# A change to a kernel

A Trainium2 kernel in raw Bass for eight cores. Each change is traced through the code before it is run; then its result is given, and at the end why.

## The inputs

From the reference program:

~~~python
D_MODEL = 1024
BATCH = 8
SEQ = 2048
DEPTH = 2
N_A_LAYERS = DEPTH // 2
N_B_LAYERS = DEPTH - N_A_LAYERS
EPS = 1e-5
SSM_EXPAND = 2
SSM_INNER = SSM_EXPAND * D_MODEL
SSM_HEAD_DIM = 64
SSM_HEADS = SSM_INNER // SSM_HEAD_DIM
SSM_GROUPS = 8
SSM_STATE = 128
SSM_CONV = 4
SSM_CHUNK = 256
SSM_CONV_DIM = SSM_INNER + 2 * SSM_GROUPS * SSM_STATE
SSM_PROJ = 2 * SSM_INNER + 2 * SSM_GROUPS * SSM_STATE + SSM_HEADS
ATT_HEAD_DIM = 64
ATT_Q_HEADS = D_MODEL // ATT_HEAD_DIM
ATT_KV_HEADS = 4
ATT_GROUP = ATT_Q_HEADS // ATT_KV_HEADS
WINDOW = 128
ROPE_THETA = 10000.0
FFN_DIM = 2816
FFN_CONV = 3
kernel_name = "yoco_mamba2_swa_sink_convffn"
def setup_inputs(seed: int = 0) -> dict:
    key = jax.random.key(seed)
    ks = jax.random.split(key, 32)
    qkv_dim = ATT_KV_HEADS * ATT_HEAD_DIM
    q_dim = ATT_Q_HEADS * ATT_HEAD_DIM
    x = jax.random.normal(ks[0], (BATCH, SEQ, D_MODEL), jnp.float32)
    positions = (jnp.arange(SEQ, dtype=jnp.int32)[None, :]
                 + jax.random.randint(ks[1], (BATCH, 1), 0, 4096, dtype=jnp.int32))
    dt0 = jnp.exp(jax.random.uniform(ks[6], (N_A_LAYERS, SSM_HEADS), jnp.float32,
                                     minval=math.log(1e-3), maxval=math.log(1e-1)))
    return {
        "x": x,
        "positions": positions,
        "a_norm": _gain(ks[2], (N_A_LAYERS, D_MODEL)),
        "a_in_proj": _dense(ks[3], (N_A_LAYERS, D_MODEL, SSM_PROJ), D_MODEL),
        "a_conv_w": jax.random.normal(ks[4], (N_A_LAYERS, SSM_CONV, SSM_CONV_DIM), jnp.float32) * (SSM_CONV ** -0.5),
        "a_conv_b": _small(ks[5], (N_A_LAYERS, SSM_CONV_DIM)),
        "a_dt_bias": dt0 + jnp.log(-jnp.expm1(-dt0)),
        "a_A_log": jnp.log(jax.random.uniform(ks[7], (N_A_LAYERS, SSM_HEADS), jnp.float32, minval=1.0, maxval=16.0)),
        "a_D": 1.0 + 0.1 * jax.random.normal(ks[8], (N_A_LAYERS, SSM_HEADS), jnp.float32),
        "a_gnorm": _gain(ks[9], (N_A_LAYERS, SSM_INNER)),
        "a_out_proj": _dense(ks[10], (N_A_LAYERS, SSM_INNER, D_MODEL), SSM_INNER),
        "kv_norm": _gain(ks[11], (D_MODEL,)),
        "w_kv": _dense(ks[12], (D_MODEL, 2 * qkv_dim), D_MODEL),
        "b_kv": _small(ks[13], (2 * qkv_dim,)),
        "k_norm": _gain(ks[14], (ATT_HEAD_DIM,)),
        "b_norm": _gain(ks[15], (N_B_LAYERS, D_MODEL)),
        "w_q": _dense(ks[16], (N_B_LAYERS, D_MODEL, q_dim), D_MODEL),
        "b_q": _small(ks[17], (N_B_LAYERS, q_dim)),
        "q_norm": _gain(ks[18], (N_B_LAYERS, ATT_HEAD_DIM)),
        "sinks": jax.random.normal(ks[19], (N_B_LAYERS, ATT_Q_HEADS), jnp.float32),
        "w_o": _dense(ks[20], (N_B_LAYERS, q_dim, D_MODEL), q_dim),
        "b_o": _small(ks[21], (N_B_LAYERS, D_MODEL)),
        "f_norm": _gain(ks[22], (DEPTH, D_MODEL)),
        "f_w_in": _dense(ks[23], (DEPTH, D_MODEL, 2 * FFN_DIM), D_MODEL),
        "f_conv_w": jax.random.normal(ks[24], (DEPTH, FFN_CONV, FFN_DIM), jnp.float32) * (FFN_CONV ** -0.5),
        "f_conv_b": _small(ks[25], (DEPTH, FFN_DIM)),
        "f_w_down": _dense(ks[26], (DEPTH, FFN_DIM, D_MODEL), FFN_DIM),
    }
~~~

## The kernel

This version passes the check below. Parts that the changes do not touch are left out, as marked.

~~~python
import math
from contextlib import ExitStack
import numpy as np
import ml_dtypes
import concourse.bass as bass
import concourse.mybir as mybir
from concourse.bass_utils import run_bass_kernel_spmd
F32 = mybir.dt.float32
BF16 = mybir.dt.bfloat16
I32 = mybir.dt.int32
AF = mybir.ActivationFunctionType
OP = mybir.AluOpType
DT_SIZE = {F32: 4, BF16: 2, I32: 4}
T = 2048
D = 1024
TB = 512
NBLK = T // TB
EPS = 1e-5
SSM_INNER = 2048
NHEAD = 32
FFN = 2816
NFC = FFN // 128
SAME_ENGINE_SYNC = True
SLOT = 16 * 128
M_TILES = [("dt",)] + [("in", g, k) for g in range(8) for k in range(3)] + [("outp", oc) for oc in range(8)]
F_GATE = {}
F_VAL = {}
_FIN = []
for _j in range(0, 4, 2):
    _FIN.append((("g", _j), ("g", _j + 1)))
for _j in range(NFC - 4):
    _FIN.append((("v", _j), ("g", _j + 4)))
for _j in range(NFC - 4, NFC, 2):
    _FIN.append((("v", _j), ("v", _j + 1)))
for _n, _pair in enumerate(_FIN):
    for _k, (_kind, _j) in enumerate(_pair):
        (F_GATE if _kind == "g" else F_VAL)[_j] = (("fin", _n), 8 * _k)
def _ffn_tiles(l):
    return [("fin", l, n) for n in range(NFC)] + [("fdn", l, n) for n in range(11)]
F_TILES = (_ffn_tiles(0) + [("wk",), ("wv",)] + [("wq", n) for n in range(4)] + [("wo", n) for n in range(4)] + _ffn_tiles(1))
NTILE = len(M_TILES) + len(F_TILES)
def _cst_layout():
    lay = {}
    off = 0
    def add(name, n):
        nonlocal off
        lay[name] = (off, n)
        off += n
    for nm in ["a_norm", "f_norm0", "f_norm1", "kv_norm", "b_norm"]:
# ... lines 50 to 71 left out
CST, NCST = _cst_layout()
CM = {"ident": (0, 128), "ones": (128, 128), "bd64": (256, 128), "perm": (384, 128),
      "mcur": (512, 128), "mprev": (640, 128), "m3": (768, 32), "um": (800, 512), "negp": (1312, 4096)}
NCM = 1312 + 4096
CF = {"identf": (0, 128), "sel127": (128, 128)}
NCF = 256
def _fm(v, nch):
    return np.ascontiguousarray(np.asarray(v, np.float32).reshape(nch, 128).T)
def _host_consts(inp):
    cst = np.zeros((128, NCST), np.float32)
    def put(name, arr):
        o, n = CST[name]
        cst[:, o:o + n] = np.asarray(arr, np.float32).reshape(128, n)
# ... lines 85 to 94 left out
    v[:96] = np.tile(inp["a_dt_bias"][0], 3)
    put("dtb3", v)
    v = np.zeros(128, np.float32)
    v[:96] = np.tile(inp["a_A_log"][0], 3)
# ... lines 99 to 116 left out
    half = 32
    inv_freq = (np.float32(10000.0) ** (-np.arange(half, dtype=np.float32) / np.float32(half))).astype(np.float32)
    put("invf", inv_freq[p % 32])
    put("sgn", np.where((p % 64) < 32, -1.0, 1.0))
# ... lines 121 to 127 left out
    put("bv", np.tile(inp["b_kv"][256:512][None, :], (128, 1)))
# ... lines 129 to 139 left out
    mprev = np.where(kk > qq, 0.0, -30000.0)
    cm[:, 512:640] = mcur
    cm[:, 640:768] = mprev
    o3 = CM["m3"][0]
    on = CM["negp"][0]
    ou = CM["um"][0]
    for h in range(32):
        for grp in range(3):
            cm[32 * grp + h, o3 + h] = 1.0
            cm[32 * grp + h, on + h * 128:on + (h + 1) * 128] = -1.0
    ue = (-54, -18, 18, 54)
    ve = (34, -2, -38, -74)
    for r in range(32):
        for q in range(4):
            cm[96 + r, ou + 4 * r + q:ou + 512:128] = 2.0 ** ue[q]
            cm[96 + r, on + 4 * r + q:on + 4096:128] = -(2.0 ** ve[q])
        for l in range(4 * r):
            cm[96 + r, on + l:on + 4096:128] = -(2.0 ** 70)
    cmb = cm.astype(ml_dtypes.bfloat16)
    cf = np.zeros((128, NCF), np.float32)
    cf[:, 0:128] = np.eye(128)
    cf[127, 128:256] = 1.0
    return cst, cmb, cf
class Op:
    __slots__ = ("eng", "fn", "deps", "signal", "count", "semkey", "inc", "idx", "grp")
class Builder:
    ENGS = ["pe", "act", "dve", "pool", "sp"]
    def __init__(self):
        self.nc = bass.Bass("TRN2", target_bir_lowering=False, dynamic_dma_scratch_size=4096)
        self.ops = {e: [] for e in self.ENGS}
        self.all_ops = []
        self.recs = {}
        self.dma_count = {}
        self.stack = ExitStack()
        self.rowbytes = {}
    def sb(self, name, shape, dt):
        name = "sb_" + name
        t = self.stack.enter_context(self.nc.sbuf_tensor(name, list(shape), dt))
        self.rowbytes[name] = int(np.prod(shape[1:])) * DT_SIZE[dt]
        return t
    def psum(self, name, shape, dt):
        name = "ps_" + name
        t = self.stack.enter_context(self.nc.psum_tensor(name, list(shape), dt))
        self.rowbytes[name] = int(np.prod(shape[1:])) * DT_SIZE[dt]
        return t
    def rect(self, ap):
        name = ap.tensor.name
        if name not in self.rowbytes:
            return None
        rb = self.rowbytes[name]
        esz = DT_SIZE[ap.dtype]
        offb = int(ap.offset) * esz
        p0 = offb // rb
        b0 = offb % rb
        dims = ap.ap
        npart = dims[0][1]
        ext = 0
        for st, n in dims[1:]:
            ext += (n - 1) * abs(st)
        b1 = b0 + (ext + 1) * esz
        ivs = None
        if name.startswith("ps_"):
            b0 = (b0 // 2048) * 2048
            b1 = ((b1 + 2047) // 2048) * 2048
        else:
            fd = [(abs(st), n) for st, n in dims[1:] if n > 1]
            if all(st > 0 for st, n in fd):
                if not fd:
                    ivs = ((b0, b0 + esz),)
                elif fd[-1][0] == 1:
                    cnt = 1
                    for st, n in fd[:-1]:
                        cnt *= n
                    if cnt <= 64:
                        starts = [0]
                        for st, n in fd[:-1]:
                            starts = [s0 + k * st for s0 in starts for k in range(n)]
                        run = fd[-1][1] * esz
                        raw = sorted((b0 + s0 * esz, b0 + s0 * esz + run) for s0 in starts)
                        merged = [list(raw[0])]
                        for lo_, hi_ in raw[1:]:
                            if lo_ <= merged[-1][1]:
                                merged[-1][1] = max(merged[-1][1], hi_)
                            else:
                                merged.append([lo_, hi_])
                        ivs = tuple((a, b_) for a, b_ in merged)
        return (name, p0, p0 + npart, b0, b1, ivs)
    @staticmethod
    def _ivs_overlap(a, b):
        i = j = 0
        while i < len(a) and j < len(b):
            if a[i][0] < b[j][1] and b[j][0] < a[i][1]:
                return True
            if a[i][1] <= b[j][1]:
                i += 1
            else:
                j += 1
        return False
    def _deps_for(self, op, reads, writes):
        deps = set()
        for is_w, aps in ((False, reads), (True, writes)):
            for ap in aps:
                r = self.rect(ap)
                if r is None:
                    continue
                name, p0, p1, b0, b1, ivs = r
                is_ps = name.startswith("ps_")
                lst = self.recs.setdefault(name, [])
                keep = []
                for rec in lst:
                    ov = not (rec[1] <= p0 or p1 <= rec[0] or rec[3] <= b0 or b1 <= rec[2])
                    if ov and ivs is not None and rec[6] is not None:
                        ov = self._ivs_overlap(ivs, rec[6])
                    if ov and (is_w or rec[4] or (is_ps and rec[5].eng != op.eng)) and rec[5] is not op:
                        deps.add(rec[5])
                    box_in = p0 <= rec[0] and rec[1] <= p1 and b0 <= rec[2] and rec[3] <= b1
                    if is_ps:
                        covered = is_w and box_in
                    else:
                        covered = is_w and box_in and ivs is not None and (len(ivs) == 1 or ivs == rec[6])
                    same_read = (not is_w) and (not rec[4]) and rec[5].eng == op.eng and rec[5].semkey == op.semkey \
                        and rec[0] == p0 and rec[1] == p1 and rec[2] == b0 and rec[3] == b1 and rec[6] == ivs
                    if not covered and not same_read:
                        keep.append(rec)
                keep.append([p0, p1, b0, b1, is_w, op, ivs])
                self.recs[name] = keep
        return deps
    def add(self, eng, fn, reads, writes, dma_sem=None):
        op = Op()
        op.eng = eng
        op.fn = fn
        op.signal = dma_sem is not None
        op.semkey = dma_sem if dma_sem is not None else eng
        op.inc = 16 if dma_sem is not None else 1
        op.count = None
        op.grp = None
        op.idx = len(self.all_ops)
        deps = self._deps_for(op, [a for a in reads if a is not None], [a for a in writes if a is not None])
        op.deps = []
        for d in deps:
            if d.semkey == eng and dma_sem is None and d.inc == 1:
                if eng == "pe" or not SAME_ENGINE_SYNC:
                    continue
            op.deps.append(d)
            d.signal = True
        self.ops[eng].append(op)
        self.all_ops.append(op)
        return op
    def mm(self, out, lhsT, rhs, start=True, stop=True):
        return self.add("pe", lambda e: e.matmul(out, lhsT, rhs, start=start, stop=stop),
                        [lhsT, rhs] + ([] if start else [out]), [out])
    def tr(self, out, in_, ident):
        return self.add("pe", lambda e: e.transpose(out, in_, ident), [in_, ident], [out])
    def act(self, out, in_, func, bias=None, scale=1.0):
        rd = [in_]
        kw = {}
        if bias is not None:
            kw["bias"] = bias
            if not isinstance(bias, (int, float)):
                rd.append(bias)
        if not isinstance(scale, (int, float)):
            rd.append(scale)
        kw["scale"] = scale
        return self.add("act", lambda e: e.activation(out, in_, func, **kw), rd, [out])
    def tt(self, out, in0, in1, op, eng="dve"):
        return self.add(eng, lambda e: e.tensor_tensor(out, in0, in1, op), [in0, in1], [out])
    def ts(self, out, in0, s1, s2, op0, op1=None, eng="dve"):
        rd = [in0] + [s for s in (s1, s2) if s is not None and not isinstance(s, (int, float))]
        if op1 is None:
            return self.add(eng, lambda e: e.tensor_scalar(out, in0, s1, None, op0), rd, [out])
        return self.add(eng, lambda e: e.tensor_scalar(out, in0, s1, s2, op0, op1), rd, [out])
    def stt(self, out, in0, scalar, in1, op0, op1):
        rd = [in0, in1] + ([] if isinstance(scalar, (int, float)) else [scalar])
        return self.add("dve", lambda e: e.scalar_tensor_tensor(out, in0, scalar, in1, op0, op1), rd, [out])
    def copy(self, out, in_, eng="dve"):
        return self.add(eng, lambda e: e.tensor_copy(out, in_), [in_], [out])
    def memset(self, ap, val, eng="dve"):
        return self.add(eng, lambda e: e.memset(ap, val), [], [ap])
    def dma(self, queue, out, in_, sem):
        return self.add(queue, lambda e: e.dma_start(out=out, in_=in_), [in_], [out], dma_sem=sem)
    def emit(self, final_waits):
        nc = self.nc
        cnt = {}
        for op in self.all_ops:
            if op.signal:
                cnt[op.semkey] = cnt.get(op.semkey, 0) + op.inc
                op.count = cnt[op.semkey]
        semkeys = sorted(cnt.keys())
        sems = {k: self.stack.enter_context(nc.semaphore("s_" + k)) for k in semkeys}
        self.nsems = len(sems)
        block = self.stack.enter_context(nc.Block())
        stats = {}
        def run(eng, e):
            waited = {}
            nw = 0
            for op in self.ops[eng]:
                need = {}
                for d in op.deps:
                    dc = (d.grp or d).count
                    if need.get(d.semkey, 0) < dc:
                        need[d.semkey] = dc
                for k, v in need.items():
                    if waited.get(k, 0) < v:
                        e.wait_ge(sems[k], v)
                        waited[k] = v
                        nw += 1
                ins = op.fn(e)
                if op.signal:
                    ins.then_inc(sems[op.semkey], op.inc)
            if eng == "sp":
                for k in final_waits:
                    if k in cnt:
                        e.wait_ge(sems[k], cnt[k])
            stats[eng] = (len(self.ops[eng]), nw)
        @block.tensor
        def _(e):
            run("pe", e)
        @block.scalar
        def _(e):
            run("act", e)
        @block.vector
        def _(e):
            run("dve", e)
        @block.gpsimd
        def _(e):
            run("pool", e)
        @block.sync
        def _(e):
            run("sp", e)
        self.stats = stats
class Flow:
    def __init__(self):
        self.q = []
        self.now = 0
    def later(self, n, fn):
        h = [self.now + n, fn, False]
        self.q.append(h)
        return h
    def _go(self, h):
        h[2] = True
        h[1]()
    def tick(self):
        self.now += 1
        while True:
            due = [h for h in self.q if not h[2] and h[0] <= self.now]
            if not due:
                break
            self._go(due[0])
        self.q = [h for h in self.q if not h[2]]
    def ensure(self, h):
        while h is not None and not h[2]:
            for x in self.q:
                if not x[2]:
                    self._go(x)
                    break
        self.q = [x for x in self.q if not x[2]]
    def drain(self):
        while self.q:
            self.ensure(self.q[-1])
    def run(self, steps):
        for _, f in steps:
            f()
            self.tick()
        self.drain()
class Ring:
    def __init__(self, K, name, nslot, w32, w16, written):
        self.K = K
        self.name = name
        self.nslot = nslot
        self.w32, self.w16, self.written = w32, w16, written
        self.buf = K.sb("ring_" + name, [128, nslot, SLOT], BF16)
        self.plan = []
        self.pos = {}
        self.issued = 0
        self.freed = set()
        self.low = 0
    def add(self, key, tile, first):
        self.pos[key] = len(self.plan)
        self.plan.append((key, tile, first))
    def upto(self, i):
        while self.issued <= min(i, len(self.plan) - 1):
            j = self.issued
            _, tile, first = self.plan[j]
            slot = j % self.nslot
            if first:
                self.K.dma("pool", self.buf[:, slot, :], self.w32[tile], f"{self.name}c{slot}")
            else:
                o = self.K.dma("sp", self.buf[:, slot, :], self.w16[tile], f"{self.name}{slot}")
                o.deps.append(self.written[tile])
            self.issued += 1
    def get(self, key):
        self.upto(self.low + self.nslot - 1)
        j = self.pos[key]
        _, tile, first = self.plan[j]
        slot = j % self.nslot
        assert j < self.issued and j >= self.low
        if first and tile not in self.written:
            self.written[tile] = self.K.dma("sp", self.w16[tile], self.buf[:, slot, :], f"{self.name}w{slot}")
            self.written[tile].signal = True
        return self.buf[:, slot, :]
    def free(self, key):
        self.freed.add(self.pos[key])
        while self.low in self.freed:
            self.low += 1
        self.upto(self.low + self.nslot - 1)
class Banks:
    def __init__(self, ids):
        self.ids = ids
        self.n = 0
    def __call__(self):
        self.n += 1
        return self.ids[(self.n - 1) % len(self.ids)]
def weave(*lists):
    tot = [sum(c for c, _ in l) or 1.0 for l in lists]
    idx = [0] * len(lists)
    done = [0.0] * len(lists)
    out = []
    while True:
        best = None
        for i, l in enumerate(lists):
            if idx[i] < len(l):
                key = (done[i] + 0.5 * l[idx[i]][0]) / tot[i]
                if best is None or key < best[0]:
                    best = (key, i)
        if best is None:
            return out
        i = best[1]
        out.append(lists[i][idx[i]])
        done[i] += lists[i][idx[i]][0]
        idx[i] += 1
def build(dumps=()):
    K = Builder()
    nc = K.nc
    FL = Flow()
    later = FL.later
    def din(name, shape, dt=F32):
        return nc.dram_tensor(name, list(shape), dt, kind="ExternalInput").ap()
    x_d = din("x", [T, D])
    pos_d = din("pos", [1, T], I32)
    cst_d = din("cst", [128, NCST])
    cm_d = din("cm", [128, NCM], BF16)
    cf_d = din("cf", [128, NCF])
    w32_d = din("w32", [NTILE, 128, SLOT])
    out_d = nc.dram_tensor("out", [T, D], F32, kind="ExternalOutput").ap()
    w16_d = nc.dram_tensor("w16", [NTILE, 128, SLOT], BF16, kind="Internal").ap()
    er_d = [nc.dram_tensor(f"er_scr{i}", [32, TB], BF16, kind="Internal").ap() for i in range(2)]
    cst = K.sb("cst", [128, NCST], F32)
    cm = K.sb("cm", [128, NCM], BF16)
    cf = K.sb("cf", [128, NCF], F32)
    xT2 = K.sb("xT", [128, 2, 8, TB], F32)
    kT = K.sb("kT", [128, 2, 2 * TB], BF16)
    vtok = K.sb("vtok", [128, 8, 256], BF16)
    prevF = K.sb("prevF", [128, 2048], F32)
    prevB = K.sb("prevB", [128, 2048], BF16)
    halo_m = K.sb("halo_m", [128, 32, 3], F32)
    fix_m = K.sb("fix_m", [128, 32, 3], F32)
    halo_f = K.sb("halo_f", [128, 2, NFC, 2], F32)
    fix_f = K.sb("fix_f", [128, 2, NFC, 2], F32)
    fixt = K.sb("fixt", [128, 32], F32)
    written = {}
    mring = Ring(K, "mw", 4, w32_d, w16_d, written)
    fring = Ring(K, "fw", 4, w32_d, w16_d, written)
    ybuf = K.sb("ybuf", [128, 16, TB], BF16)
    hM = K.sb("hM", [128, 8, TB], BF16)
    xcb = K.sb("xcb", [128, 2, 2, TB], BF16)
    BCb = K.sb("BCb", [128, 2, 2, TB], BF16)
    macc = K.sb("macc", [128, 4, TB], F32)
    Btok = K.sb("Btok", [128, 4, 128], BF16)
    xtok = K.sb("xtok", [128, 4, 256], BF16)
    xE = K.sb("xE", [128, 4, 256], BF16)
    CBb = K.sb("CBb", [128, 512], BF16)
    Er = K.sb("Er", [128, 4, TB], BF16)
    Eb = K.sb("Eb", [128, 2, 512], BF16)
    Wt = K.sb("Wt", [128, 2, 512], BF16)
# ... lines 514 to 545 left out
    def xin(tl):
        return xin_a[:, tl, :] if tl < 2 else xin_b[:, tl - 2, :]
    def C(name, j=None, n=None):
        o, w = CST[name]
        if j is None:
            return cst[:, o:o + w]
        return cst[:, o + j:o + j + (n or 1)]
    def CMv(name):
        o, w = CM[name]
        return cm[:, o:o + w]
    ident = CMv("ident")
    ones = CMv("ones")
    identf = cf[:, 0:128]
    sel127 = cf[:, 128:256]
    for b in range(NBLK):
        for t, key in enumerate(M_TILES):
            mring.add((b,) + key, t, b == 0)
        for t, key in enumerate(F_TILES):
            fring.add((b,) + key, len(M_TILES) + t, b == 0)
    def t16(v):
        return v.rearrange("p (a n) -> p a n", n=128)
# ... lines 567 to 576 left out
    K.copy(AHs[96:128, :], CMv("um")[96:128, :])
    K.act(avec[0:96, :], C("alog3")[0:96, :], AF.Exp)
    K.ts(avec[0:96, :], avec[0:96, :], -1.0, None, OP.mult)
    K.act(esink[:], C("sink"), AF.Exp)
    silu_q = []
    def flush_silu():
        for f in silu_q:
            f()
        silu_q.clear()
    def rstd(dst, bank, n):
        K.act(dst, ps[:, bank, :], AF.Ln, bias=epsb[:, 0:1], scale=1.0 / n)
        K.act(dst, dst, AF.Exp, scale=-0.5)
    class Stats:
        def __init__(self, bank, sq, n, cnt=8):
            self.bank, self.sq, self.n, self.cnt, self.i = bank, sq, n, cnt, 0
        def square(self, src):
            i = self.i
            self.i += 1
            v = self.sq[:, i % 2, :]
            K.act(v, src, AF.Square)
            def mm():
                K.mm(ps[:, self.bank, :], ones, v, start=(i == 0), stop=(i == self.cnt - 1))
            return later(2, mm)
    def conv(acc, pb, taps, bias, fix, halo):
        n = len(taps) - 1
        K.act(acc, pb, AF.Identity, bias=bias, scale=taps[n])
        K.act(halo, pb[:, TB - n:TB], AF.Copy)
        K.tt(acc[:, 0:n], acc[:, 0:n], fix, OP.add)
        for k in range(n - 1, -1, -1):
            s = n - k
            K.stt(acc[:, s:TB], pb[:, 0:TB - s], taps[k], acc[:, s:TB], OP.mult, OP.add)
    def split3(AH, src, tmp):
        K.copy(AH[0:96, :], src[0:96, :])
        K.tt(tmp[0:96, :], src[0:96, :], AH[0:96, :], OP.subtract)
        K.copy(AH[32:64, :], tmp[32:64, :])
        K.copy(AH[64:96, :], tmp[64:96, :])
        K.tt(tmp[64:96, :], tmp[64:96, :], AH[64:96, :], OP.subtract)
        K.copy(AH[64:96, :], tmp[64:96, :])
    er_write = {}
    er_fetch = {}
    def mixer_steps(b):
# ... lines 618 to 623 left out
        S = []
        st = Stats(yb, msq, D)
        hs = {}
        for tl in range(4):
            for c2 in range(2):
                def ld(tl=tl, c2=c2):
                    bk = b_in()
                    for q in range(4):
                        K.tr(ps[:, bk, q * 128:(q + 1) * 128], xin(tl)[:, (4 * c2 + q) * 128:(4 * c2 + q + 1) * 128], identf)
                    later(1, lambda: K.act(xT[:, 4 * c2:4 * c2 + 4, tl * 128:(tl + 1) * 128],
                                           ps[:, bk, :].rearrange("p (c n) -> p c n", c=4), AF.Copy))
                S.append((1000.0, ld))
        for c in range(0, 8, 2):
            def sqs(c=c):
                FL.drain() if solo else None
                for c_ in (c, c + 1):
                    hs["st"] = st.square(xT[:, c_, :])
            S.append((900.0, sqs))
        def napply():
            FL.ensure(hs["st"])
            rstd(mln[:], yb, D)
            for c in range(8):
                K.stt(hM[:, c, :], xT[:, c, :], C("a_norm", c), mln[:], OP.mult, OP.mult)
        S.append((600.0, lambda: None))
        S.append((600.0, napply))
        def dt1():
            w = mring.get((b, "dt"))[:, 0:768].rearrange("p (a n) -> p a n", n=96)
            bk = b_x()
            for kc in range(8):
                K.mm(ps[0:96, bk, :], w[:, kc, :], hM[:, kc, :], start=(kc == 0), stop=(kc == 7))
            mring.free((b, "dt"))
            def fbuf(x):
                return x[:].rearrange("p a n -> p (a n)").bitcast(F32)[0:96, :]
            e, d3, a3, tm = fbuf(Eb), fbuf(Wt), fbuf(Cs), fbuf(xE)[:, 0:TB]
            K.act(e, ps[0:96, bk, :], AF.Exp, bias=C("dtb3")[0:96, :])
            K.act(d3, e, AF.Ln, bias=1.0)
            K.ts(a3, d3, avec[0:96, :], None, OP.mult)
            for t in range(4):
                sl = slice(t * 128, (t + 1) * 128)
                K.add("dve", (lambda en, sl=sl: en.tensor_tensor_scan(e[:, sl], onesf[0:96, :], a3[:, sl], 0.0, OP.mult, OP.add)),
                      [onesf[0:96, :], a3[:, sl]], [e[:, sl]])
            K.act(eAb[:], e[0:32, :], AF.Exp)
            er_write[b] = K.dma("sp", er_d[b % 2], eAb[:], f"erw{b % 2}")
            fetch(0)
            for t in range(4):
                sl = slice(t * 128, (t + 1) * 128)
                K.act(Ssb[0:32, sl], e[0:32, sl], AF.Exp, bias=e[0:32, t * 128 + 127:t * 128 + 128], scale=-1.0)
            K.tt(Ssb[0:32, :], Ssb[0:32, :], d3[0:32, :], OP.mult)
            K.copy(Ssb[32:64, :], e[32:64, :])
            K.ts(a3, d3, 2.0 ** -60, None, OP.max)
            K.act(a3, a3, AF.Ln)
            K.tt(a3, e, a3, OP.subtract)
            split3(AHl, e, tm)
            split3(AHs, a3, tm)
        S.append((1800.0, dt1))
        def fetch(g):
            o = K.dma("sp", Er[:], er_d[b % 2][4 * g:4 * g + 4, :].unsqueeze(0).to_broadcast([128, 4, TB]), "er")
            o.deps.append(er_write[b])
        def dt2():
            bk = b_x()
            for t in range(4):
                K.tr(ps[:, bk, t * 64:(t + 1) * 64], Ssb[:, t * 128:(t + 1) * 128], identf[0:64, 0:64])
            K.copy(tokS[:].rearrange("p a n -> p (a n)"), ps[:, bk, 0:256])
            bk = b_x()
            K.mm(ps[:, bk, 0:128].rearrange("p (a n) -> p a n", a=4), sel127, tokS[:, :, 32:64])
            K.act(cdec[:].rearrange("p a n -> p (a n)"), ps[:, bk, 0:128], AF.Exp)
        ready = {}
        def inproj(g):
            out = []
            for i in range(6):
                def f(i=i):
                    key = (b, "in", g, i // 2)
                    w = t16(mring.get(key))
                    bk = b_in()
                    for kc in range(8):
# ... lines 699 to 701 left out
                    if i >= 4:
                        silu_q.append(lambda: K.act(ybuf[:, 2 * g + i - 4, :], ps[:, bk, :], AF.Silu))
                        if i == 5:
                            ready[g] = later(1, flush_silu)
                        return
                    j = 2 * g + i if i < 2 else (16 + g if i == 2 else 24 + g)
                    acc = macc[:, i, :]
                    def post():
                        conv(acc, ps[:, bk, :], [C(f"cw{k}", j) for k in range(4)], C("cb", j), fix_m[:, j, :], halo_m[:, j, :])
                        dst = xcb[:, g % 2, i, :] if i < 2 else BCb[:, g % 2, i - 2, :]
                        silu_q.append(lambda: K.act(dst, acc, AF.Silu))
                    later(1, post)
                out.append((1726.0, f))
# ... lines 715 to 720 left out
            def cb():
                FL.ensure(ready[g])
                bk = b_x()
                for t in range(4):
                    K.mm(ps[:, bk, t * 128:(t + 1) * 128], Bg[:, t * 128:(t + 1) * 128], Cg[:, t * 128:(t + 1) * 128])
                h["cb"] = later(1, lambda: K.act(CBb[:], ps[:, bk, :], AF.Copy))
            def xtr():
                bk = b_x()
                pb = ps[:, bk, :].bitcast(BF16)
                for t in range(4):
                    for c in range(2):
                        K.tr(pb[:, t * 256 + c * 128:t * 256 + (c + 1) * 128], xc[:, c, t * 128:(t + 1) * 128], ident)
                def post():
                    K.act(xtok[:].rearrange("p a n -> p (a n)"), pb, AF.Copy)
                    K.tt(xE[:].rearrange("p a (h d) -> p a h d", d=64), xtok[:].rearrange("p a (h d) -> p a h d", d=64),
                         tokS[:, :, 4 * g:4 * g + 4].unsqueeze(3).to_broadcast([128, 4, 4, 64]), OP.mult)
                h["x"] = later(1, post)
            def btr():
                bk = b_x()
                pb = ps[:, bk, :].bitcast(BF16)
                for t in range(4):
                    K.tr(pb[:, t * 128:(t + 1) * 128], Bg[:, t * 128:(t + 1) * 128], ident)
                h["b"] = later(1, lambda: K.act(Btok[:].rearrange("p a n -> p (a n)"), pb[:, 0:512], AF.Copy))
# ... lines 744 to 752 left out
                def v4(x):
                    return x.rearrange("p (h n) -> p h n", h=4)
                def post():
                    FL.ensure(h["cb"])
                    K.act(Eb[:, t % 2, :], ps[:, bk, :], AF.Exp)
                    K.tt(v4(Cs[:, t % 2, :]), Er[:, :, sl], Cg[:, sl].unsqueeze(1).to_broadcast([128, 4, 128]), OP.mult)
                    K.tt(v4(Wt[:, t % 2, :]), v4(Eb[:, t % 2, :]), CBb[:, sl].unsqueeze(1).to_broadcast([128, 4, 128]), OP.mult)
                    if t == 3 and g < 7:
                        fetch(g + 1)
# ... lines 762 to 784 left out
                def post():
                    K.tt(prevF[:, gs], stmp[:], ps[:, bk, 0:256], OP.add)
                    K.act(prevB[:, gs], prevF[:, gs], AF.Copy)
# ... lines 788 to 790 left out
                    def ypost():
                        for j in range(2):
                            K.stt(ytmp[:, j, :], xc[:, j, ts_], C("Dc", 2 * g + j), ps[:, yb, j * 256:(j + 1) * 256], OP.mult, OP.add)
                        K.tt(ybuf[:, 2 * g:2 * g + 2, ts_], ytmp[:], ybuf[:, 2 * g:2 * g + 2, ts_], OP.mult)
# ... lines 795 to 804 left out
            def a():
                FL.ensure(gy[g]["y"])
                for c in range(2):
                    K.act(msq[:, c, :], ybuf[:, 2 * g + c, :], AF.Square)
            def m():
                bk = b_x()
                for c in range(2):
                    K.mm(ps[:, bk, :], ones, msq[:, c, :], start=(c == 0), stop=(c == 1))
                def post():
                    rstd(mln[:], bk, 256)
                    for c in (2 * g, 2 * g + 1):
                        K.stt(ybuf[:, c, :], ybuf[:, c, :], C("gn", c), mln[:], OP.mult, OP.mult)
                gy[g]["n"] = later(1, post)
# ... lines 818 to 833 left out
            def m(o, k, hi):
                K.tt(o, C(f"cw{k}"), hl[:, :, hi], OP.mult, eng="pool")
# ... lines 836 to 862 left out
                    def post():
                        K.tt(xT[:, oc, :], xT[:, oc, :], ps[:, bk, :], OP.add)
                        hs["st2"] = st2.square(xT[:, oc, :])
                    hs["op"] = later(1, post)
                S.append((1726.0, f))
        def end():
            FL.ensure(hs["op"])
            FL.ensure(hs["st2"])
            rstd(fln[:], yb, D)
        S.append((200.0, end))
        return S
    def rest_steps(b):
# ... lines 875 to 878 left out
        S = []
        hs = {}
        def norm_apply(outs):
            for lo in range(0, len(outs), 4):
                def f(lo=lo):
                    for dst, c, gain in outs[lo:lo + 4]:
                        K.stt(dst, xT[:, c, :], gain, fln[:], OP.mult, OP.mult)
                S.append((1500.0, f))
        def stats_end(name):
            def f():
                FL.ensure(hs[name + "p"])
                FL.ensure(hs[name])
                rstd(fln[:], ids[-1], D)
            S.append((1000.0, f))
# ... lines 893 to 907 left out
                    def post():
                        conv(acc, ps[:, bk, :], [C(f"fcw{l}_{k}", j) for k in range(3)], C(f"fcb{l}", j),
                             fix_f[:, l, j, :], halo_f[:, l, j, :])
                        silu_q.append(lambda: K.act(uF[:, j, :], acc, AF.Silu))
                        if j % 4 == 3 or j == NFC - 1:
                            hv[j // 4] = later(0, flush_silu)
# ... lines 914 to 925 left out
                    def post():
                        jl = min(j // 4 * 4 + 3, NFC - 1)
                        FL.ensure(hv["g", jl])
                        FL.ensure(hv[j // 4])
                        K.tt(uF[:, j, :], uF[:, j, :], ps[:, bk, :], OP.mult)
# ... lines 931 to 938 left out
            def hfix():
                FL.ensure(hv["u"])
                hl, fx = halo_f[:, l], fix_f[:, l]
                t = fixt[:, 0:NFC]
                K.tt(fx[:, :, 0], C(f"fcw{l}_0"), hl[:, :, 0], OP.mult, eng="pool")
                K.tt(t, C(f"fcw{l}_1"), hl[:, :, 1], OP.mult, eng="pool")
                K.tt(fx[:, :, 0], fx[:, :, 0], t, OP.add, eng="pool")
                K.tt(fx[:, :, 1], C(f"fcw{l}_0"), hl[:, :, 1], OP.mult, eng="pool")
                if l == 0:
                    rope_tables(b)
# ... lines 949 to 967 left out
                        def post():
                            K.tt(xT[:, oc, :], xT[:, oc, :], ps[:, bk, :], OP.add)
                            if not last:
                                hs["fs"] = st.square(xT[:, oc, :])
# ... lines 972 to 975 left out
        def rope_tables(b):
# ... lines 977 to 981 left out
            TWO_PI = 2.0 * math.pi
# ... lines 983 to 999 left out
        def attn():
# ... lines 1001 to 1004 left out
            L = [facc[:, 0, :], facc[:, 1, :]]
            Q = [facc[:, 2, :], facc[:, 3, :], uTail[:, 0, :]]
# ... lines 1007 to 1024 left out
                    def post():
                        if n >= 3:
                            FL.ensure(hq["c", n - 3])
                        K.act(Q[r], ps[:, bk, :], AF.Identity, bias=bias)
                        K.act(fsq[:, n % 2, :], Q[r], AF.Square)
                    hq["a", n] = later(1, post)
                return (1726.0, f)
            def stat(n):
                def f():
                    FL.ensure(hq["a", n])
                    bk = bk_()
                    K.mm(ps[:, bk, :], CMv("bd64"), fsq[:, n % 2, :])
                    def post():
                        rstd(L[n % 2], bk, 64)
                        K.stt(qn[:, n % 2, :], Q[n % 3], C("kn") if n < 2 else C("qn"), L[n % 2], OP.mult, OP.mult)
                    hq["b", n] = later(1, post)
                return (400.0, f)
            def rot(n):
                def f():
                    FL.ensure(hq["b", n])
                    bk = bk_()
                    K.mm(ps[:, bk, :], CMv("perm"), qn[:, n % 2, :])
                    def post():
                        dst = kT[:, n, ko:ko + TB] if n < 2 else qT_v[:, (n - 2) // 4, (n - 2) % 4, :]
                        q, t = Q[n % 3], Tt[n % 2]
                        K.tt(t, qn[:, n % 2, :], cosT[:], OP.mult)
                        K.tt(q, ps[:, bk, :], sinT[:], OP.mult)
                        K.tt(dst, t, q, OP.add)
                    hq["c", n] = later(1, post)
                return (400.0, f)
            def vproj(tl):
                def f():
                    w = fring.get((b, "wv")).rearrange("p (a n) -> p a n", n=256)
                    bk = bk_()
                    for kc in range(8):
                        K.mm(ps[:, bk, 0:256], hkvT[:, kc, tl * 128:(tl + 1) * 128], w[:, kc, :], start=(kc == 0), stop=(kc == 7))
                    if tl == 3:
                        fring.free((b, "wv"))
                    later(1, lambda: K.tt(vtok[:, (b % 2) * 4 + tl, :], ps[:, bk, 0:256], C("bv"), OP.add))
                return (900.0, f)
# ... lines 1065 to 1098 left out
                def f():
                    if u == 0:
                        FL.drain()
                    P0 = half * 64
                    bk = b_s()
                    sc = ps[:, bk, :].rearrange("p (i q) -> p i q", i=4)
                    K.mm(sc, kT[P0:P0 + 64, pi, (kt % 8) * 128:(kt % 8 + 1) * 128], qT_v[P0:P0 + 64, pi, :, nl * 128:(nl + 1) * 128],
                         start=True, stop=False)
                    K.mm(sc, ident, CMv("mprev" if prev else "mcur").unsqueeze(1).to_broadcast([128, 4, 128]), start=False, stop=True)
                    info[u] = later(1, lambda: K.act(PTb[:, u % 4, :], ps[:, bk, :], AF.Exp, scale=0.125))
# ... lines 1109 to 1126 left out
                        def norm():
                            v = dtot.rearrange("p (i q) -> p i q", i=4)
                            K.tt(v, ps[:, bd_, :].rearrange("p (i q) -> p i q", i=4),
                                 esink[:, pi * 4:pi * 4 + 4].unsqueeze(2).to_broadcast([128, 4, 128]), OP.add)
                            K.act(dtot, dtot, AF.Ln)
                            K.act(dtot, dtot, AF.Exp, scale=-1.0)
                            K.tt(attT_v[:, pi, :, nl * 128:(nl + 1) * 128], ps[:, bo_, :].rearrange("p (i q) -> p i q", i=4), v, OP.mult)
                        cur["n"] = later(1, norm)
                return (430.0, f)
            LAG = 2
# ... lines 1137 to 1154 left out
                    def post():
                        K.stt(xT[:, oc, :], ps[:, bk, :], C("bo", oc), xT[:, oc, :], OP.add, OP.add)
                        hs["as"] = st.square(xT[:, oc, :])
# ... lines 1158 to 1164 left out
                    def f(tl=tl, c2=c2):
                        if tl == 0 and c2 == 0:
                            FL.ensure(hs["fsp"])
                        bk = bo()
                        for q in range(4):
                            K.tr(ps[:, bk, q * 128:(q + 1) * 128], xT[:, 4 * c2 + q, tl * 128:(tl + 1) * 128], identf)
                        def post():
                            K.act(xo_v[:, tl, c2 * 512:(c2 + 1) * 512], ps[:, bk, :], AF.Copy)
                            if c2 == 1:
                                K.dma("sp", out_d[t0 + tl * 128:t0 + (tl + 1) * 128, :], xo_v[:, tl, :], f"out{tl}")
                        later(1, post)
# ... lines 1176 to 1189 left out
_CACHE = {}
def _lay_weights(inp):
    w = np.zeros((NTILE, 128, SLOT), np.float32)
    def cols(m, c0, n):
        k = m.shape[0] // 128
        return m[:, c0:c0 + n].reshape(k, 128, n).transpose(1, 0, 2)
# ... lines 1196 to 1200 left out
    for t, key in enumerate(M_TILES + F_TILES):
# ... lines 1202 to 1237 left out
def _prep_inputs(inputs):
    inp = {k: np.asarray(v) for k, v in inputs.items()}
    cst, cmb, cf = _host_consts(inp)
    shared = {"cst": cst, "cm": cmb, "cf": cf, "w32": _lay_weights(inp)}
    maps = []
    for c in range(8):
        m = dict(shared)
        m["x"] = np.ascontiguousarray(inp["x"][c])
        m["pos"] = np.ascontiguousarray(inp["positions"][c].reshape(1, T).astype(np.int32))
        maps.append(m)
    return maps
def kernel(**inputs):
    maps = _prep_inputs(inputs)
    K, _ = build()
    res = run_bass_kernel_spmd(K.nc, maps, core_ids=list(range(8)))
    return np.stack([np.asarray(r["out"], dtype=np.float32) for r in res.results], axis=0)
~~~

## The check

Each version is built for the chip and then run in the instruction-level simulator with its race detector on. The run must end, and the outputs must be finite and agree with the reference within bounds. A version can fail by a data race, a semaphore race, a deadlock, NaN or inf, wrong values, a read of memory that it has not written, or a refusal by the build. The simulator fills memory that was never written with NaN and refuses most reads of bytes that still belong to an earlier tile. The race detector takes semaphore waits and drains, with what follows from them, as order. Queue order serves between TensorE's matmuls and transposes, except in the row-tile case below; on another engine it does not order a compute instruction's write after an earlier compute instruction's read, whatever the distance. It also counts as data races, when nothing orders them, two engines on one PSUM bank and 32-partition quadrant, reads included; two matmuls from different row tiles of one tiling mode into one bank and quadrant; and two Pool instructions in which different Q7 cores both read or both write the same 16 partitions, the cores being counted from each operand's start partition. A wait on an engine's compute instruction covers its earlier compute instructions. Most reads of SBUF or PSUM bytes last written under another tensor's name are refused, padding included.

## Change 1, to the kernel above

~~~diff
--- before.py
+++ after.py
@@ -22,6 +22,7 @@
 NFC = FFN // 128
 SAME_ENGINE_SYNC = True
 SLOT = 16 * 128
+SWITCH = 300
 M_TILES = [("dt",)] + [("in", g, k) for g in range(8) for k in range(3)] + [("outp", oc) for oc in range(8)]
 F_GATE = {}
 F_VAL = {}
@@ -161,7 +162,15 @@
     cf[127, 128:256] = 1.0
     return cst, cmb, cf
 class Op:
-    __slots__ = ("eng", "fn", "deps", "signal", "count", "semkey", "inc", "idx", "grp")
+    __slots__ = ("eng", "fn", "deps", "order", "signal", "count", "semkey", "inc", "idx", "cost", "lat", "tab", "prio")
+def _n(ap):
+    k = 1
+    for _, c in ap.ap[1:]:
+        k *= c
+    return k
+def _f32(*aps):
+    return any(a is not None and not isinstance(a, (int, float)) and DT_SIZE[a.dtype] == 4 for a in aps)
+TABLE = {AF.Silu: 1, AF.Sin: 1, AF.Exp: 2, AF.Ln: 2}
 class Builder:
     ENGS = ["pe", "act", "dve", "pool", "sp"]
     def __init__(self):
@@ -264,19 +273,21 @@
                 keep.append([p0, p1, b0, b1, is_w, op, ivs])
                 self.recs[name] = keep
         return deps
-    def add(self, eng, fn, reads, writes, dma_sem=None):
+    def add(self, eng, fn, reads, writes, dma_sem=None, cost=200.0, lat=0.0, tab=0):
         op = Op()
+        op.cost, op.lat, op.tab = cost, lat, tab
+        op.prio = None
         op.eng = eng
         op.fn = fn
         op.signal = dma_sem is not None
         op.semkey = dma_sem if dma_sem is not None else eng
         op.inc = 16 if dma_sem is not None else 1
         op.count = None
-        op.grp = None
         op.idx = len(self.all_ops)
         deps = self._deps_for(op, [a for a in reads if a is not None], [a for a in writes if a is not None])
+        op.order = sorted(deps, key=lambda d: d.idx)
         op.deps = []
-        for d in deps:
+        for d in op.order:
             if d.semkey == eng and dma_sem is None and d.inc == 1:
                 if eng == "pe" or not SAME_ENGINE_SYNC:
                     continue
@@ -287,9 +298,10 @@
         return op
     def mm(self, out, lhsT, rhs, start=True, stop=True):
         return self.add("pe", lambda e: e.matmul(out, lhsT, rhs, start=start, stop=stop),
-                        [lhsT, rhs] + ([] if start else [out]), [out])
+                        [lhsT, rhs] + ([] if start else [out]), [out], cost=max(70.0, 0.418 * _n(out)))
     def tr(self, out, in_, ident):
-        return self.add("pe", lambda e: e.transpose(out, in_, ident), [in_, ident], [out])
+        return self.add("pe", lambda e: e.transpose(out, in_, ident), [in_, ident], [out],
+                        cost=250.0 if _f32(in_) else 80.0)
     def act(self, out, in_, func, bias=None, scale=1.0):
         rd = [in_]
         kw = {}
@@ -300,30 +312,104 @@
         if not isinstance(scale, (int, float)):
             rd.append(scale)
         kw["scale"] = scale
-        return self.add("act", lambda e: e.activation(out, in_, func, **kw), rd, [out])
+        c = (200.0 if isinstance(scale, (int, float)) else 360.0) + 0.8 * _n(out)
+        return self.add("act", lambda e: e.activation(out, in_, func, **kw), rd, [out], cost=c, tab=TABLE.get(func, 0))
     def tt(self, out, in0, in1, op, eng="dve"):
-        return self.add(eng, lambda e: e.tensor_tensor(out, in0, in1, op), [in0, in1], [out])
+        n = _n(out)
+        c = (150.0 + 1.06 * n if _f32(out, in0, in1) else 80.0 + 0.65 * n) if eng == "dve" else 200.0 + 1.8 * n
+        return self.add(eng, lambda e: e.tensor_tensor(out, in0, in1, op), [in0, in1], [out], cost=c)
     def ts(self, out, in0, s1, s2, op0, op1=None, eng="dve"):
         rd = [in0] + [s for s in (s1, s2) if s is not None and not isinstance(s, (int, float))]
+        c = 150.0 + 0.6 * _n(out)
         if op1 is None:
-            return self.add(eng, lambda e: e.tensor_scalar(out, in0, s1, None, op0), rd, [out])
-        return self.add(eng, lambda e: e.tensor_scalar(out, in0, s1, s2, op0, op1), rd, [out])
+            return self.add(eng, lambda e: e.tensor_scalar(out, in0, s1, None, op0), rd, [out], cost=c)
+        return self.add(eng, lambda e: e.tensor_scalar(out, in0, s1, s2, op0, op1), rd, [out], cost=c)
     def stt(self, out, in0, scalar, in1, op0, op1):
         rd = [in0, in1] + ([] if isinstance(scalar, (int, float)) else [scalar])
-        return self.add("dve", lambda e: e.scalar_tensor_tensor(out, in0, scalar, in1, op0, op1), rd, [out])
+        return self.add("dve", lambda e: e.scalar_tensor_tensor(out, in0, scalar, in1, op0, op1), rd, [out],
+                        cost=190.0 + 1.1 * _n(out))
     def copy(self, out, in_, eng="dve"):
-        return self.add(eng, lambda e: e.tensor_copy(out, in_), [in_], [out])
+        return self.add(eng, lambda e: e.tensor_copy(out, in_), [in_], [out], cost=150.0 + 0.55 * _n(out))
     def memset(self, ap, val, eng="dve"):
         return self.add(eng, lambda e: e.memset(ap, val), [], [ap])
     def dma(self, queue, out, in_, sem):
-        return self.add(queue, lambda e: e.dma_start(out=out, in_=in_), [in_], [out], dma_sem=sem)
+        n = _n(out) * DT_SIZE[out.dtype] * out.ap[0][1]
+        n = max(n, _n(in_) * DT_SIZE[in_.dtype] * in_.ap[0][1])
+        return self.add(queue, lambda e: e.dma_start(out=out, in_=in_), [in_], [out], dma_sem=sem,
+                        cost=900.0 if queue == "pool" else 60.0, lat=n / 310.0)
+    def schedule(self):
+        n = len(self.all_ops)
+        left = [len(op.order) for op in self.all_ops]
+        succ = [[] for _ in range(n)]
+        for op in self.all_ops:
+            for d in op.order:
+                succ[d.idx].append(op)
+        rdy = [0.0] * n
+        t = {e: 0.0 for e in self.ENGS}
+        future = {e: [] for e in self.ENGS}
+        ready = {e: [] for e in self.ENGS}
+        out = {e: [] for e in self.ENGS}
+        dma_free = 0.0
+        table = 0
+        def key(op):
+            return op.prio if op.prio is not None else op.idx
+        for op in self.all_ops:
+            if left[op.idx] == 0:
+                future[op.eng].append((0.0, op.idx))
+        done = 0
+        while done < n:
+            best = None
+            for e in self.ENGS:
+                if ready[e]:
+                    s = t[e]
+                elif future[e]:
+                    s = max(t[e], min(future[e])[0])
+                else:
+                    continue
+                if best is None or s < best[0]:
+                    best = (s, e)
+            s, e = best
+            ready[e] += [(key(self.all_ops[i]), i) for x, i in future[e] if x <= s]
+            future[e] = [x for x in future[e] if x[0] > s]
+            if e == "act":
+                pick = min(ready[e], key=lambda x: x[0] + (SWITCH if self.all_ops[x[1]].tab not in (0, table) else 0))
+            else:
+                pick = min(ready[e])
+            ready[e].remove(pick)
+            op = self.all_ops[pick[1]]
+            fin = s + op.cost
+            if op.tab and op.tab != table:
+                fin += 1283.0
+                table = op.tab
+            t[e] = fin
+            if op.semkey != e:
+                dma_free = max(dma_free, fin + 1500.0) + op.lat
+                fin = dma_free
+            out[e].append(op)
+            done += 1
+            for d in succ[op.idx]:
+                i = d.idx
+                r = fin + (60.0 if d.eng == e else 120.0)
+                if e == "pe" and d.eng == "pe":
+                    r = fin
+                if r > rdy[i]:
+                    rdy[i] = r
+                left[i] -= 1
+                if left[i] == 0:
+                    future[d.eng].append((rdy[i], i))
+        self.ops = out
+        self.est = max(t.values())
     def emit(self, final_waits):
         nc = self.nc
+        for op in self.all_ops:
+            op.order = sorted(set(op.order) | set(op.deps), key=lambda d: d.idx)
+        self.schedule()
         cnt = {}
-        for op in self.all_ops:
-            if op.signal:
-                cnt[op.semkey] = cnt.get(op.semkey, 0) + op.inc
-                op.count = cnt[op.semkey]
+        for e in self.ENGS:
+            for op in self.ops[e]:
+                if op.signal:
+                    cnt[op.semkey] = cnt.get(op.semkey, 0) + op.inc
+                    op.count = cnt[op.semkey]
         semkeys = sorted(cnt.keys())
         sems = {k: self.stack.enter_context(nc.semaphore("s_" + k)) for k in semkeys}
         self.nsems = len(sems)
@@ -335,7 +421,7 @@
             for op in self.ops[eng]:
                 need = {}
                 for d in op.deps:
-                    dc = (d.grp or d).count
+                    dc = d.count
                     if need.get(d.semkey, 0) < dc:
                         need[d.semkey] = dc
                 for k, v in need.items():
~~~

### Trace

1. The hunks, in order.
 - `SWITCH = 300`: a constant for the ACT picker.
 - `Op.__slots__`: drops `grp`, adds `order`, `cost`, `lat`, `tab`, `prio`; helpers `_n`, `_f32`, `TABLE`.
 - `add`: stores costs, keeps all found deps in `op.order`, and iterates them sorted by index.
 - `mm`, `tr`, `act`, `tt`, `ts`, `stt`, `copy`, `dma`: pass costs only. Operands, shapes and banks are unchanged.
 - `schedule`: new; it reorders each engine's list.
 - `emit`: merges `op.deps` into `op.order`, schedules, and counts per engine list instead of over `all_ops`.
 - `run`: `dc = d.count` replaces `(d.grp or d).count`.
 No tensor, PSUM bank or semaphore name is added. Part of `ssd`, `proj`, the attention body and others is left out.

2. Names. In the printed lines `grp` is only ever set to None, so `(d.grp or d)` equals `d`. `_n(ap)` multiplies counts of `ap.ap[1:]`; for `ps[:, bk, :]` that is 512, a cost of 214. `dma` calls `out.ap[0][1]`, and both SBUF and DRAM operands are APs. For ring tiles `_n` is 2048, times 4 bytes, times 128 = 1 MiB, giving `lat` 3382. `_f32` looks up `DT_SIZE[a.dtype]` for three dtypes, the ones `rect` already uses. These are numbers for the picker only.

3. Can the new lists deadlock? An op becomes a candidate only when `left[i] == 0`, after every member of `op.order` was placed. The placement sequence is therefore one topological order, and each engine's list is a subsequence of it. `emit` first adds `set(op.deps)`, so manual edges such as `o.deps.append(self.written[tile])` and `o.deps.append(er_write[b])` are included. Every wait targets an op placed earlier. No cycle exists.

4. Are semaphore values right? For compute engines `semkey` is the engine, and counts follow `self.ops[e]`, the list emitted. If the second signalled PE op in trace order moves first, it receives count 1 and its increment gives 1. DMA keys: `mwc0` is used only on pool, `mw0` and `mww0` only on sp. Successive loads of one slot are linked by WAW; a `mww0` read is followed by the next load through WAR, and the next `mww0` reads that load. `er` is linked by WAW on `Er`. `out{tl}` is linked through `xo_v`. The counts increase in dependency order, so these semaphores stay sound.

5. DRAM is invisible to `rect`, which returns None for `w16_d` and `er_d`. Could `er_write[2]` pass block 0's last fetch from `er_d[0]`? `fetch(0)` of block 1 overwrites `Er` and so depends on the last fetch of block 0. Block 1's products go into `Cs`, and block 2's `dt1` reuses `Cs`, `Eb` and `Wt` before or beside the `eAb` write; the scan that makes `e` needs `a3` in `Cs`. That order is by data. The w16 reads carry `written[tile]`. Closed.

6. PSUM. Every PE write rounds to whole banks, and the WAW edges keep accumulation groups in sequence, start flags included. The skipped PE-to-PE wait is still backed by list order, because `order` keeps the edge. Readers on two engines get edges through `is_ps and rec[5].eng != op.eng`.

7. Now the record pruning, which the diff does not touch. `same_read` drops an earlier read when a later op on the same engine reads the same rectangle, and no edge runs from the first reader to the second (`is_w or rec[4]` is false). In a fixed queue the later reader stands for the earlier one. Under `schedule` it need not: the first reader R1 may wait on another operand while R2 is placed. A writer W then holds only R2 in `deps` and `order`. Question: does data flow close each case anyway?

8. `conv`: the ACT reads of `pb` and of `pb[:, TB - n:TB]` round to the same bank, so only the halo read stays. The Identity may be held by `acc` while the halo copy goes. The next matmul still depends on the last `stt` reading the bank, and that `stt` reads `acc`, written by Identity. Closed by `acc[:, s:TB]`.

9. `hM[:, kc, :]` is read by many PE groups per block, and only the last stays. The next `napply` needs `mln`, whose WAR reaches `gn` for g=7, which needs the gate outputs, and the `mln` chain reaches back through g=6 to 0. Closed against `napply`. `hfix`: `t` and `fx[:, :, 1]` both read `hl[:, :, 1]`, but the boxes of `fx[:, :, 0]` and `fx[:, :, 1]` overlap, so the second product follows the add that reads `t`. Closed.

10. Short-lived buffers with two PE readers are different. `Bg[:, t*128...]` is read by `cb` and then `btr`, in block 0 into different `b_x` banks. If `cb`'s bank is held longer, the transposes are placed first; the silu for g+2 then names only `btr`. The index gap is large, so this is possible rather than likely. `wv`: `w[:, kc, :]` is read for tl=0..3 into rotating banks, and the refill of that slot names only tl=3.

11. `PTb[:, u % 4, :]` is tightest. Exp of unit u writes it; unit u+4 overwrites it. Its uses are a value product to `bo_` and a sum to `bd_`, as `norm` implies; those matmuls are left out, so their order is unseen. `norm` reads `bd_` first, then two ACT passes of about 600 each, then reads `bo_` last. If the value product is first in trace order, unit 4's product waits for `bo_` while its sum goes to the early-freed `bd_`. The record for slot 0 is then the sum alone. Score 8 needs only a score bank and can be placed in that window of about 2 µs, and Exp 8 waits on the sum and score 8, neither covering the later value product. That is an unordered write against a read. With the opposite matmul order or doubled banks the window shrinks.

12. Does anything else restore the order? `waited` only removes waits. The priority `op.idx` favours the earlier reader only when both are ready. The Trainium skill's PSUM page says matmuls start and complete in program order, but the program order itself is now the scheduled one, so it gives no protection.

13. Weighing. Deadlock, semaphore values, legality and space close in steps 1 to 4, and accumulation in step 6. What remains is the missing WAR edge from `same_read`, harmless where long data chains reach the writer, open for `PTb`, `Bg` and `wv`. It depends on modelled times and left-out lines, so it is not certain. With four blocks and many attention units to hit it, the forecast is a data race on SBUF between a displaced reader and the next writer.

Verdict before the run: it fails with a data race (chance of passing: 42 in 100).

### Result

The version failed with a data race.

~~~text
RaceCondition: Single-core race (core 0)
WRITE(sb_facc) without proper synchronization with prior op READ(sb_facc) which is PE instruction #2454, but this WRITE is only synchronized with PE instructions through #2444.
Prior Instruction I-3050 :  PE Matmult out=[dt.float32@ps_ps_set+3072:[[4096, 64], [1, 512]]] in=[dt.bfloat16@sb_facc_set+1536:[[4096, 128], [1, 512]], dt.bfloat16@sb_vtok_set+256:[[2048, 128], [1, 64]]] start_tensor_calc=False stop_tensor_calc=True tile_size=(128, 64) tile_position=(0, 0)  update:S[s_pe]++1
Current Instruction I-13621 : ACT Activation out=[dt.bfloat16@sb_facc_set+1536:[[4096, 128], [1, 512]]] in=[dt.float32@ps_ps_set+2560:[[4096, 128], [1, 512]], 0, 0.125, 0] func=ActivationFunctionType.Exp  update:S[s_act]++1
~~~

## Trying a fix

Steps 7 and 11 found it: Exp I-13621 rewrites `sb_facc` at 1536, likely `PTb`, waiting only through PE #2444, while displaced value product I-3050 is #2454. The new `schedule` invalidates `same_read`; every reader must remain recorded. This also mends step 10's `Bg` and `wv`.

~~~diff
--- before.py
+++ after.py
@@ -267,7 +267,5 @@
                     else:
                         covered = is_w and box_in and ivs is not None and (len(ivs) == 1 or ivs == rec[6])
-                    same_read = (not is_w) and (not rec[4]) and rec[5].eng == op.eng and rec[5].semkey == op.semkey \
-                        and rec[0] == p0 and rec[1] == p1 and rec[2] == b0 and rec[3] == b1 and rec[6] == ivs
-                    if not covered and not same_read:
+                    if not covered:
                         keep.append(rec)
                 keep.append([p0, p1, b0, b1, is_w, op, ivs])
~~~

Each writer now holds an edge to every overlapping reader, and `run` waits for the largest count among them, whatever order `schedule` chose. All edges still point to earlier trace operations, so no cycle arises. Record lists for constants and `AHl` grow, but only in the builder. The remaining risk is a reordered pair in left-out code or DRAM, which `rect` cannot see, and a changed schedule that exposes it; the printed DRAM cases are ordered. Chance of passing: 80 in 100.

The patched version passed the check.

The run confirms that keeping reader records removes the race; it was not run on a chip. The patch cures the fault and keeps `schedule`, giving up only overlaps in which a write, or in PSUM another engine's read, passed a forgotten reader. "every reader must remain recorded" and "an edge to every overlapping reader" are too wide: `if not covered:` still drops one once a covering write depends on it. `Bg` and `wv` share the mended line but were not tested alone. `PTb` and the value product rest on left-out lines.

## Why change 1 failed

The deciding rule comes from the message and the code: a write must be ordered after every reader of the bytes it replaces, directly or through other operations, wherever that reader was scheduled. Before the change PE ran in trace order, so a wait on the last reader's count covered the earlier ones. The Trainium skill's architecture page calls unsynchronised concurrent access to one memory a real hazard, so a chip could feed altered probabilities to the matmul; not run.

The trace in hindsight. Step 7 decided it, by asking whether the later reader still stands for the earlier once the list is reordered; step 11 placed it on `PTb` against the Exp. The message fits a value product as the displaced reader, likely in slot 3, where the worked example used slot 0. The window, and the order of value and sum matmuls, rested on left-out lines.

Step 2 is false where it says "For ring tiles `_n` is 2048, times 4 bytes": that holds only for first-pass loads from `w32_d`. Later loads and write-backs are BF16 on both sides, 524288 bytes and `lat` about 1691. The picker alone uses it.

The `Bg` and `wv` cases of step 10 are not named by the message. The patched version keeps their read records, so it lacks those gaps.

To carry over. When a trace-ordered instruction list becomes a reordered one, recheck each pruning of dependency records that lets the last same-engine reader stand for earlier ones, since no edge may hold those readers in order.
